# A change to a kernel

A Trainium2 kernel in Tile. Each change is traced through the code before it is run; then its result is given, and at the end why.

## The inputs

From the reference program:

~~~python
D_MODEL = 1024
BATCH = 1
SEQ = 256
DEPTH = 1
GRID_W = 64
CTX_LEN = 256
A_HEADS = 8
A_HEAD_DIM = 64
D_A = A_HEADS * A_HEAD_DIM
LORA_W = 64
LORA_A = 64
LORA_G = 128
B_HEADS = 8
B_HEAD_DIM = 64
D_B = B_HEADS * B_HEAD_DIM
WIN_H = 8
WIN_W = 16
N_EXPERTS = 16
N_GROUPS = 4
EXPERTS_PER_GROUP = N_EXPERTS // N_GROUPS
TOP_K = 2
D_EXPERT = 512
RMS_EPS = 1e-6
GN_EPS = 64e-5
IN_SPLITS = (D_A, D_A, D_A, 2 * LORA_W, 2 * LORA_A, LORA_G, D_B, D_B, D_B, D_MODEL, D_MODEL)
IN_COLS = sum(IN_SPLITS)
IN_OFFSETS = tuple(int(o) for o in np.cumsum(IN_SPLITS)[:-1])
DEPTH_2 = 2
HEAD_DIM = 64
POOL_WIDTH = D_MODEL // 4
POOL_WINDOWS = (2, 4, 8, 16)
N_POOL_GROUPS = len(POOL_WINDOWS)
POOL_GC = POOL_WIDTH // N_POOL_GROUPS
ATTN_WIDTH = D_MODEL - POOL_WIDTH
N_ATTN_HEADS = ATTN_WIDTH // HEAD_DIM
DIL_PATTERNS = ((128, 1), (512, 4), (2048, 16))
HEADS_PER_PATTERN = N_ATTN_HEADS // len(DIL_PATTERNS)
ROT_DIM = HEAD_DIM // 4
ROPE_THETA = 500000.0
BLK = 128
PLE_DIM = 256
def setup_inputs(seed=0):
    out = dict(first_inputs(seed))
    for name, value in second_inputs(seed + 1).items():
        if name != "x":
            out[name + "_2"] = value
    return out
def setup_inputs(seed=0):
    import zlib
    import numpy as np
    out = dict(_drawn_inputs(seed))
    spreads = {}
    factors = {'rw_w_lora_b': 5.422,
     'rw_k_k': 2.828,
     'rw_k_a': 3.783,
     'rw_ln_g': 3.91,
     'rw_ln_b': 7.392,
     'na_q_g': 8.0,
     'na_k_g': 8.0,
     'na_rpb': 3.584,
     'norm1_2': 5.631,
     'pool_scale_2': 5.9,
     'norm2_2': 8.029,
     'norm3_2': 200.0,
     'final_norm_2': 21.448,
     'p_2': 4.937,
     'w_gate_2': 7.021,
     'w_ple_2': 4.935}
    for name, (base, spread) in spreads.items():
        noise = np.random.default_rng([zlib.crc32(name.encode()), seed]).standard_normal(out[name].shape)
        drawn = base * np.exp(spread * noise) if base else spread * noise
        out[name] = jnp.asarray(drawn.astype(out[name].dtype))
    for name, factor in factors.items():
        out[name] = (out[name] * factor).astype(out[name].dtype)
    return out
~~~

## The kernel

This version passes the check below. Parts that the changes do not touch are left out, as marked.

~~~python
import math
from contextlib import ExitStack
import concourse.bass as bass
import concourse.tile as tile
from concourse import mybir
from concourse._compat import with_exitstack
F32 = mybir.dt.float32
F32R = mybir.dt.float32r
F16 = mybir.dt.float16
I32 = mybir.dt.int32
AF = mybir.ActivationFunctionType
ALU = mybir.AluOpType
AX = mybir.AxisListType
PSUM = bass.MemoryType.PSUM
D = 1024
T = 256
P = 128
KD = D // P
CDEC = math.exp(-0.5)
# ... lines 20 to 25 stand in the diff
        'moe_w1', 'moe_w3', 'moe_w2', 'p_2', 'positions_2', 'norm1_2', 'w_in_2', 'pool_w_2',
        'pool_scale_2', 'w_out_2', 'norm2_2', 'w_up_2', 'w_down_2', 'norm3_2', 'w_gate_2', 'w_ple_2',
        'final_norm_2']
_OUTS = [((1, 256, 1024), 'float32')]
# ... lines 30 to 36 stand in the diff
    while live:
        for g in list(live):
            if g[0] <= n:
                try:
                    next(g[1])
                except StopIteration:
                    live.remove(g)
        n += 1
class Pair:
    def __init__(self, hi, lo):
        self.hi, self.lo = hi, lo
    def __getitem__(self, ix):
        return Pair(self.hi[ix], self.lo[ix])
class Kernel:
# ... lines 51 to 54 left out
    def pool(self, st, name, bufs=1, **kw):
        return st.enter_context(self.tc.tile_pool(name=name, bufs=bufs, reuse_waits="tile", **kw))
    def psum(self, st, n=4):
# ... lines 58 to 62 left out
    def bank(self, tag="mm", bufs=None, dtype=F32, name="mm"):
        return self.ps.tile([P, 512], dtype, tag=tag, bufs=bufs or self.nbanks, name=name)
    def rsqrt(self, y, x, pool, shape):
# ... lines 66 to 69 left out
        v.tensor_scalar(t.bitcast(I32), x.bitcast(I32), 1, None, op0=ALU.arith_shift_right)
        v.tensor_scalar(u.bitcast(I32), t.bitcast(I32), -1.0, float(0x5f3759df), op0=ALU.mult, op1=ALU.add)
        if shape[1] == 1:
            v.tensor_scalar(t, x, -0.5, None, op0=ALU.mult)
        for i in range(3):
            if shape[1] == 1:
# ... lines 76 to 81 left out
    def mm3(self, out, l, r, start, stop, **kw):
        mm = self.nc.tensor.matmul
        mm(out, l.hi, r.hi, start=start, stop=False, **kw)
        mm(out, l.hi, r.lo, start=False, stop=False, **kw)
        mm(out, l.lo, r.hi, start=False, stop=stop, **kw)
# ... lines 87 to 93 stand in the diff
        nc.vector.tensor_tensor(lo, src, hi.bitcast(F32), op=ALU.subtract)
        return Pair(hi, lo)
# ... lines 96 to 119 stand in the diff
    def transpose8(self, src, dst_fn, nk=KD, tag="mm", bufs=None):
        for k0 in range(0, nk, 4):
            n = min(4, nk - k0)
            b = self.bank(tag, bufs)
            for j in range(n):
                self.nc.tensor.transpose(b[:, j * P:(j + 1) * P], src[:, (k0 + j) * P:(k0 + j + 1) * P], self.ident)
            dst_fn(k0, n, b[:, :n * P].rearrange("p (k t) -> p k t", t=P))
    def constants(self):
        nc, c = self.nc, self.keep
        self.ones = c.tile([P, 1], F32, name="ones")
        nc.gpsimd.memset(self.ones, 1.0)
        self.ident = c.tile([P, P], F32, name="ident")
        nc.gpsimd.memset(self.ident, 1.0)
        nc.gpsimd.affine_select(self.ident, self.ident, pattern=[[-1, P]], compare_op=ALU.is_equal, fill=0.0,
                                base=0, channel_multiplier=1)
# ... lines 135 to 147 left out
        at = {}
        for name, src, n in plan:
# ... lines 150 to 157 left out
        self.col = {k: self.cols[:, s:s + n] for k, (s, n) in at.items()}
# ... lines 159 to 165 left out
    def modulation(self, q):
# ... lines 167 to 169 left out
        for h in range(2):
            raw = self.wp[0].tile([P, 4, 512], F32, tag="wr", name="wr", bufs=3)
# ... lines 172 to 176 left out
        row = self.tmp.tile([2, 512], F32, tag="mrow", name="mrow", bufs=1)
# ... lines 178 to 184 left out
    def modulation_rest(self, pool):
# ... lines 186 to 193 left out
        for q in range(4, 12):
            acc = pool.tile([P, 512], F32, tag="mra", name="mra", bufs=1)
            for k in range(8):
                raw = pool.tile([P, 512], F32, tag="mr", name="mr", bufs=3)
# ... lines 198 to 219 left out
        row = pool.tile([32, P], F32, tag="mra", name="frow", bufs=1)
# ... lines 221 to 239 left out
        tiles = [pool.tile([P, 512], F32, tag=n, name="gf", bufs=b) for n, b in (("mr", 3),) * 3 + (("mra", 1),)]
# ... lines 241 to 265 left out
        src = [pool.tile([P, 2, D], F32, name=n) for n in ("xin", "cin")]
        for s, n in enumerate(("x", "ctx")):
            nc.sync.dma_start(src[s], a[n][0].rearrange("(s p) d -> p s d", p=P))
        raw = pool.tile([P, KD, 2, 256], F32, name="hraw")
# ... lines 270 to 304 left out
    def proj_tokens(self, src, c0, n, tiles, evac, nk=KD):
        banks = [self.bank() for _ in tiles]
# ... lines 307 to 315 left out
        for _ in self.proj_tokens(src, c0, 512, [xT[:, :, t * P:(t + 1) * P] for t in range(2)], evac):
            pass
    def proj_features(self, src, c0, nblk, parts, evac, nk=KD):
        banks = [self.bank() for _ in range(nblk)]
# ... lines 320 to 337 left out
        nc.gpsimd.iota(ti, pattern=[[0, P]], base=0, channel_multiplier=1)
        nc.gpsimd.iota(si, pattern=[[1, P]], base=0, channel_multiplier=0)
        cell = [c]
        f = lambda n: cell[0].tile([P, P], F32, name=n)
        tt, ts = nc.vector.tensor_tensor, nc.vector.tensor_scalar
# ... lines 343 to 346 left out
        ts(pf, ti, 0.0, None, op0=ALU.add)
        ts(sf, si, 0.0, None, op0=ALU.add)
        self.cum = {}
        for d, (ge_i, ge_e, half) in enumerate(((ALU.is_ge, ALU.is_gt, ALU.is_lt), (ALU.is_le, ALU.is_lt, ALU.is_ge))):
# ... lines 351 to 358 left out
        for j, (mul, add) in enumerate(((1.0, -63.0), (1.0, -64.0), (-1.0, 64.0), (-1.0, 63.0))):
            ts(self.off[:, j:j + 1], pf[:, 0:1], mul * -0.5 * CDEC, add * -0.5 * CDEC, op0=ALU.mult, op1=ALU.add)
            ts(self.offn[:, j:j + 1], pf[:, 0:1], mul * 0.5 * CDEC, add * 0.5 * CDEC, op0=ALU.mult, op1=ALU.add)
        self.half = c.tile([P, 2, 2], F32, name="half")
# ... lines 363 to 366 left out
        for d, (st, inc) in enumerate(((ALU.is_gt, ALU.is_ge), (ALU.is_lt, ALU.is_le))):
# ... lines 368 to 406 left out
    def bc(self, pool, src, name, n=512):
# ... lines 408 to 463 left out
        mm = nc.tensor.matmul
        tt, stt = nc.vector.tensor_tensor, nc.vector.scalar_tensor_tensor
# ... lines 466 to 476 left out
        nc.scalar.activation(th, ba, AF.Tanh, scale=0.5)
# ... lines 478 to 496 left out
        def turn(src, dst):
            b = self.bank()
            for p in range(2):
                nc.tensor.transpose(b[:, p * P:(p + 1) * P], src[:, p * P:(p + 1) * P], self.ident)
            nc.scalar.activation(dst, b[:, 0:256].rearrange("p (a t) -> p a t", a=2), AF.Copy)
# ... lines 502 to 510 left out
        stt(u, tha, 1.0, kk, op0=ALU.add, op1=ALU.mult)
# ... lines 512 to 517 left out
        tt(kh, u, pinv, op=ALU.mult)
# ... lines 519 to 527 left out
        mm, tt = nc.tensor.matmul, nc.vector.tensor_tensor
# ... lines 529 to 532 left out
        half = (slice(0, 64), slice(64, 128))
# ... lines 534 to 537 left out
        st = 2 // nj
# ... lines 539 to 603 left out
    def solve(self, s, d, mk, rr, rq):
        nc, pool = self.nc, self.rp
        mm, tt = nc.tensor.matmul, nc.vector.tensor_tensor
        half = (slice(0, 64), slice(64, 128))
# ... lines 608 to 610 left out
        col = lambda h: slice(64 * h, 64 * h + 64)
# ... lines 612 to 624 left out
        mm(bz, self.id16, i8, start=True, stop=False, skip_group_check=True)
# ... lines 626 to 669 left out
        for j in range(4):
            mm(bz[:, j * P:(j + 1) * P], tT[:, j, :], rq[:, :, j, :], start=(j == 0), stop=False, skip_group_check=True)
        nc.scalar.activation(z0, bz, AF.Copy)
        tt(rr, rr, bv, op=ALU.subtract)
# ... lines 674 to 679 left out
        for j in range(4):
            mm(bz[:, j * P:(j + 1) * P], tT[:, j, :], rq[:, :, j, :], start=False, stop=True, skip_group_check=True)
        nc.scalar.activation(rr, bv, AF.Copy)
        yield
    def rwkv(self, gates, rest):
        units = [(i, d, g) for i in range(4) for d, g in ((0, 0), (1, 0), (0, 1), (1, 1))]
# ... lines 686 to 696 stand in the diff
        self.yaT = Pair(*(self.zp.tile([P, 4, 256], F32R, tag=f"tl{n}", name=f"yaT{n}") for n in "wa"))
        h3 = lambda ap: ap.rearrange("p (h n) -> p h n", n=64)
        b3 = lambda s, k: s[:, :, None].to_broadcast([P, k, 64])
        def norm(t, g):
            fs = slice(256 * g, 256 * g + 256)
            y, w = self.zp.tile([P, 512], F32, tag=("wlb", "alb")[t] + str(g), name="yn").rearrange("p (a n) -> a p n", a=2)
            by = self.spare()
            for p in range(2):
                nc.tensor.transpose(by[:, p * P:(p + 1) * P], self.y[t][:, 256 * g + p * P:256 * g + (p + 1) * P],
                                    self.ident)
# ... lines 707 to 709 left out
            nc.vector.tensor_reduce(mu, h3(by), axis=AX.X, op=ALU.add)
# ... lines 711 to 720 left out
        def turn(t, g, y):
            b = self.spare()
            for p in range(2):
                nc.tensor.transpose(b[:, p * P:(p + 1) * P], y[:, p * P:(p + 1) * P], self.ident)
            self.split_into(self.yaT[:, 2 * g:2 * g + 2, t * P:(t + 1) * P],
                            b[:, 0:256].rearrange("p (k t) -> p k t", k=2))
        todo = [norm(1, 0), norm(0, 0)]
# ... lines 728 to 736 left out
    def split_into(self, dst, src):
        self.nc.scalar.activation(dst.hi, src, AF.Copy)
        self.nc.vector.tensor_tensor(dst.lo, src, dst.hi.bitcast(F32), op=ALU.subtract)
    def na_inputs(self):
        nc, w = self.nc, self.a["w_in"][0]
        tt, ts = nc.vector.tensor_tensor, nc.vector.tensor_scalar
        gq, gk = self.ni.tile([P, 1], F32, name="gq"), self.ni.tile([P, 1], F32, name="gk")
        for g, src in ((gq, "na_q_g"), (gk, "na_k_g")):
            for h in range(2):
                nc.scalar.dma_start(g[64 * h:64 * h + 64, :], self.a[src].rearrange("a n -> n a"))
        ts(gq, gq, 0.125, None, op0=ALU.mult)
# ... lines 748 to 764 left out
        def turn(z, dstT, gain, i):
            self.transpose8(z, lambda k0, n, bb: nc.scalar.activation(
                dstT[:, k0:k0 + n, i * P:(i + 1) * P], bb, AF.Copy, scale=gain), 4, "nn", 2)
        todo = []
        yield from self.proj_tokens(w, 1920, 512, self.tokens(2), normed(self.qT, gq))
        for _ in self.proj_tokens(w, 2432, 512, self.tokens(4), normed(self.kT, gk)):
# ... lines 771 to 773 left out
        for _ in self.proj_tokens(w, 2944, 512, self.tokens(4),
                                  lambda i, b: nc.scalar.activation(self.vb[i], b, AF.Copy)):
# ... lines 776 to 778 left out
    def gates(self, pool):
        nc, w = self.nc, self.a["w_in"][0]
        for q in range(8):
            b = self.bank("gg", 1)
            for k2 in range(4):
                raw = pool.tile([P, 2, 256], F32, tag="wr", name="wr", bufs=3)
# ... lines 785 to 801 left out
                raw = pool.tile([P, 2, 256], F32, tag="wr", name="wr", bufs=3)
# ... lines 803 to 833 left out
        ts, tt = nc.vector.tensor_scalar, nc.vector.tensor_tensor
# ... lines 835 to 838 left out
        nc.gpsimd.iota(ki, pattern=[[1, 64]], base=0, channel_multiplier=0, allow_small_or_imprecise_dtypes=True)
# ... lines 840 to 842 left out
        ts(ji, ji, 0.0, 48.0, op0=ALU.max, op1=ALU.min)
        ts(m, ki, ji, None, op0=ALU.subtract)
        ts(m2, m, 16.0, None, op0=ALU.is_lt)
        ts(m, m, 0.0, None, op0=ALU.is_ge)
        tt(m, m, m2, op=ALU.mult)
# ... lines 848 to 850 left out
    def na(self):
        nc, pool = self.nc, self.tmp
        ts, tt = nc.vector.tensor_scalar, nc.vector.tensor_tensor
# ... lines 854 to 871 left out
        def turn(s, p, q, t):
            if t == 0:
                out["pt", p, q] = pool.tile([P, 4, 256], F32, tag="npt", name="npt", bufs=2)
            pt = out["pt", p, q]
            self.transpose8(s, lambda k0, n, bb: nc.scalar.activation(
                pt[:, k0:k0 + n, t * P:(t + 1) * P], bb, AF.Copy), 4, "nn", 2)
# ... lines 878 to 887 left out
        todo = []
# ... lines 889 to 902 left out
    def merge(self, out):
        nc, a = self.nc, self.a
        tt, stt = nc.vector.tensor_tensor, nc.vector.scalar_tensor_tensor
        next(out)
        ws = [self.weights(a["proj_a"][0][:, q * 512:(q + 1) * 512], 512) for q in range(2)]
        banks = [self.bank() for _ in range(4)]
        def product(q, ks):
            for j in range(4):
                o = banks[2 * q + j // 2][:, 256 * (j % 2):256 * (j % 2) + 256]
                for k in ks:
                    self.mm3(o, ws[q][:, k, j * P:(j + 1) * P], self.yaT[:, k, :], start=(k == 0 and j % 2 == 0),
                             stop=(k == 3), skip_group_check=True)
        for q in range(2):
            product(q, (0, 1))
        for _ in out:
# ... lines 918 to 923 left out
        for q in range(2):
            product(q, (2, 3))
            for j in range(2):
                u = self.gp.tile([P, 512], F32, tag=f"y{j}", name="mu2")
                js = slice(4 * q + 2 * j, 4 * q + 2 * j + 2)
                stt(u, fl(self.gt[:, js, :]), 1.0, banks[2 * q + j], op0=ALU.add, op1=ALU.mult)
                tt(u, u, fl(self.gt[:, 8 + js.start:8 + js.stop, :]), op=ALU.add)
                nc.scalar.activation(fl(mT.hi[:, js, :]), u, AF.Copy)
                nc.gpsimd.tensor_tensor(fl(mT.lo[:, js, :]), u, fl(mT.hi[:, js, :].bitcast(F32)), op=ALU.subtract)
        self.rbank = self.spare()
        self.norm_next(self.fac[:, 8:16], self.rt.tile([P, 8, 256], F32, name="h2raw"))
        def done(t, n, b):
            u = self.gp.tile([P, 512], F32, tag=f"y{t}", name="mo")
            c = slice(n * 512, (n + 1) * 512)
            tt(u, b, m2row[:, c], op=ALU.mult)
# ... lines 939 to 944 stand in the diff
        self.lg = self.rt.tile([P, 2, 16], F32, name="lg")
        for t in range(2):
            stt(self.lg[:, t], self.rbank[:, t * 16:t * 16 + 16], self.rs[t], self.rsh, op0=ALU.mult, op1=ALU.add)
    def router_inputs(self, pool):
        nc = self.nc
        b = self.spare()
        for k in range(8):
            nc.tensor.matmul(b[:, 0:16], self.fac[:, 16 + k:17 + k].to_broadcast([P, P]), self.rw[:, k, :],
                             start=(k == 0), stop=(k == 7))
        self.rsh = pool.tile([P, 16], F32, name="rsh")
        nc.scalar.activation(self.rsh, b[:, 0:16], AF.Copy)
    def router(self, pool):
        nc, a = self.nc, self.a
        tt, ts, stt = nc.vector.tensor_tensor, nc.vector.tensor_scalar, nc.vector.scalar_tensor_tensor
        tl = lambda n, w=16: pool.tile([P, 2, w], F32, name=n)
        sc, sel, pr, gs, g1, ing = tl("sc"), tl("sel"), tl("pr", 24), tl("gs", 4), tl("g1", 1), tl("ing", 4)
        nc.scalar.activation(sc, self.lg, AF.Tanh, scale=0.5)
        stt(sel, sc, 0.5, self.rbh[:, None, :].to_broadcast([P, 2, 16]), op0=ALU.mult, op1=ALU.add)
        ts(sc, sc, 0.5, 0.5, op0=ALU.mult, op1=ALU.add)
# ... lines 964 to 970 left out
        nc.gpsimd.iota(desc, pattern=[[-1, 16]], base=16, channel_multiplier=0, allow_small_or_imprecise_dtypes=True)
# ... lines 972 to 980 left out
        tt(s4, s4, ib, op=ALU.min)
        o1, o2 = tl("o1"), tl("o2")
        first_max(o1, sel, 16)
        stt(sel, o1, NEG, sel, op0=ALU.mult, op1=ALU.add)
        first_max(o2, sel, 16)
        tt(o1, o1, o2, op=ALU.add)
        gate = tl("gate")
        tt(gate, sc, o1, op=ALU.mult)
        nc.vector.tensor_reduce(g1[:, :, 0], gate, axis=AX.X, op=ALU.add)
        nc.vector.reciprocal(g1, g1)
        tt(gate, gate, g1.to_broadcast([P, 2, 16]), op=ALU.mult)
        return gate, o1
    def moe(self, st):
        nc = self.nc
        tt, ts, stt = nc.vector.tensor_tensor, nc.vector.tensor_scalar, nc.vector.scalar_tensor_tensor
        mm = nc.tensor.matmul
        rows = self.pool(st, "rows")
        scrow, shrow, self.m5row = (rows.tile([P, D], F32, name=n) for n in ("scrow", "shrow", "m5row"))
        for i, row in enumerate((scrow, shrow, self.m5row)):
            self.factor_row(row, i + 1)
        pool = self.pool(st, "moe")
        h = Pair(pool.tile([P, 2, D], F32R, name="h2h"), pool.tile([P, 2, D], F32R, name="h2l"))
        for t in range(2):
            xn = self.rt.tile([P, D], F32, tag="xn", name="xn", bufs=2)
            for n in range(2):
                c = slice(512 * n, 512 * n + 512)
                nc.gpsimd.tensor_tensor(xn[:, c], self.x[:, t, c], scrow[:, c], op=ALU.mult)
            nc.scalar.activation(xn, xn, AF.Copy, scale=self.rs[t])
            nc.gpsimd.tensor_tensor(xn, xn, shrow, op=ALU.add)
# ... lines 1010 to 1022 stand in the diff
        mm(b[:, 16:32], ones, mask[:, 0], start=True, stop=False)
        mm(b[:, 16:32], tri, mask[:, 1], start=False, stop=True)
        place = pool.tile([P, 2, 16], F32, name="place")
        placer = pool.tile([P, 2, 16], F32R, name="placer")
# ... lines 1027 to 1127 stand in the diff
        out = []
        for i in range(2):
            for c, n in ((256, 512), (768, 256), (1024, 512), (1536, 256), (1792, 512), (2304, 256), (0, 256)):
                out += self.blocks(a["w_in_2"][i], c, n)
            for n in range(2):
                out += self.blocks(a["w_out_2"][i], 512 * n, 512)
            for f in range(9):
                if f < 8:
                    out += self.blocks(a["w_up_2"][i], 512 * f, 512)
                if f:
                    for n in range(2):
                        out += self.blocks(a["w_down_2"][i][(f - 1) * 512:f * 512], 512 * n, 512, 4)
            for n in range(2):
                out += self.blocks(a["w_ple_2"][i], 512 * n, 512, 2)
                out += self.blocks(a["w_gate_2"][i], 512 * n, 512)
# ... lines 1143 to 1260 stand in the diff
    def second_rotary(self, w):
        nc, a, c = self.nc, self.a, self.keep
        ts, tt, stt = nc.vector.tensor_scalar, nc.vector.tensor_tensor, nc.vector.scalar_tensor_tensor
        pi = w.tile([P, 2], I32, name="posi")
        with nc.allow_non_contiguous_dma("256 positions"):
            nc.gpsimd.dma_start(pi, a["positions_2"][0].rearrange("(t p) -> p t", p=P))
        pf = w.tile([P, 2], F32, name="posf")
        ts(pf, pi, 0.0, None, op0=ALU.add)
        ang, r, q, n = (w.tile([P, 2, 8], F32, name=x) for x in ("ang", "rred", "qred", "nrev"))
        ni = w.tile([P, 2, 8], I32, name="ni")
        for i in range(8):
            ts(ang[:, :, i], pf, float(500000.0 ** (-2.0 * i / 16)), None, op0=ALU.mult)
        ts(ni, ang, 1.0 / (2 * math.pi), None, op0=ALU.mult)
        ts(n, ni, 0.0, None, op0=ALU.add)
# ... lines 1275 to 1284 left out
        tt(q, q, r, op=ALU.max)
        ts(q, q, -1.0, math.pi / 2, op0=ALU.mult, op1=ALU.add)
        nc.scalar.activation(self.cos, q, AF.Sin)
    def second_masks(self, w):
        nc, c = self.nc, self.bc2
        ts, tt = nc.gpsimd.tensor_scalar, nc.gpsimd.tensor_tensor
        iota = lambda out, pattern, base, mul: nc.gpsimd.iota(out, pattern=pattern, base=base, channel_multiplier=mul,
                                                              allow_small_or_imprecise_dtypes=True)
# ... lines 1293 to 1295 left out
        nc.gpsimd.iota(pi, pattern=[[0, 1]], base=0, channel_multiplier=1)
# ... lines 1297 to 1351 left out
        raw = xT[:, ks, t * P:(t + 1) * P] if plain else self.ly.tile([P, 4, P], F32, tag="xraw", name="xraw", bufs=2)
        nc.vector.tensor_tensor(raw, b, g, op=ALU.mult)
# ... lines 1354 to 1372 left out
    def halves(self, src, lT, done, first=None):
        tiles = [lT[:, :, t * P:(t + 1) * P] for t in range(2)]
# ... lines 1375 to 1397 left out
        ts, tt = nc.vector.tensor_scalar, nc.vector.tensor_tensor
        xT, w = self.xT, a["w_in_2"][i]
        tiles = [xT[:, :, t * P:(t + 1) * P] for t in range(2)]
# ... lines 1401 to 1429 left out
        def turn(dst, o):
            for t in range(2):
                for q in range(2):
                    yield
                    b = self.bank("nn")
                    for j in range(3):
                        c = o + 128 * (3 * q + j)
                        nc.tensor.transpose(b[:, j * P:(j + 1) * P], zqk[t][:, c:c + P], self.ident)
                    nc.scalar.activation(dst[:, 3 * q:3 * q + 3, t * P:(t + 1) * P],
                                         b[:, 0:384].rearrange("p (k t) -> p k t", k=3), AF.Copy)
# ... lines 1440 to 1500 left out
        pts, bo, rest = {}, [], {}
# ... lines 1502 to 1539 left out
        tt, stt = nc.vector.tensor_tensor, nc.vector.scalar_tensor_tensor
        xT = self.xT
        acc = [[self.bank("nn") for n in range(2)] for t in range(2)]
        state = {}
        def up(f):
            banks = [self.bank() for _ in range(2)]
            for h in range(2):
                wt = self.weights(a["w_up_2"][i][h * 512:(h + 1) * 512, f * 512:(f + 1) * 512], 512)
                for j in range(4):
                    o = banks[j // 2][:, 256 * (j % 2):256 * (j % 2) + 256]
                    for k in range(4):
                        self.mm3(o, wt[:, k, j * P:(j + 1) * P], xT[:, 4 * h + k, :],
                                 start=(h == 0 and k == 0 and j % 2 == 0), stop=(h == 1 and k == 3), skip_group_check=True)
                    self.tick()
            hd = state[f] = Pair(pool.tile([P, 4, 256], F32R, tag="fh", name="fh", bufs=2),
                                 pool.tile([P, 4, 256], F32R, tag="fl", name="fl", bufs=2))
            for j in range(2):
                u = pool.tile([P, 512], F32, tag="fu", name="fu", bufs=2)
                nc.scalar.activation(u, banks[j], AF.Relu)
                tt(u, u, u, op=ALU.mult)
                d = hd[:, 2 * j:2 * j + 2, :]
                self.split_into(Pair(d.hi.rearrange("p a t -> p (a t)"), d.lo.rearrange("p a t -> p (a t)")), u)
        def down(f):
            hd = state.pop(f)
            for n in range(2):
                wt = self.weights(a["w_down_2"][i][f * 512:(f + 1) * 512, n * 512:(n + 1) * 512], 512)
                for t in range(2):
                    for k in range(4):
                        self.mm3(acc[t][n], hd[:, k, t * P:(t + 1) * P], wt[:, k, :], start=(f == 0 and k == 0),
                                 stop=(f == 7 and k == 3))
                    self.tick()
                    if f == 7:
                        o = self.x[:, t, n * 512:(n + 1) * 512]
                        stt(o, acc[t][n], r2[:, t:t + 1], o, op0=ALU.mult, op1=ALU.add)
                        self.updated(t, n)
# ... lines 1575 to 1586 left out
        stt = nc.vector.scalar_tensor_tensor
# ... lines 1588 to 1595 left out
        state = {}
# ... lines 1597 to 1624 left out
    for _ in gen:
        pass
@with_exitstack
def body(ctx, tc, a, out, dbg=None):
# ... lines 1629 to 1642 left out
        pair = lambda p, n: Pair(*(p.tile([P, 8, 256], F32R, tag=n + i, name=n + i) for i in "hl"))
        hl = pair(hp, "hl")
# ... lines 1645 to 1679 left out
        k.wp = [new(ctx, n, side="right") for n in ("wr", "wh", "wl")]
# ... lines 1681 to 1714 left out
    arrays, args = {}, {}
# ... lines 1716 to 1725 left out
~~~

## The check

Each version is built for the chip and then run in the instruction-level simulator with its race detector on. The run must end, and the outputs must be finite and agree with the reference within bounds. A version can fail by a data race, a semaphore race, a deadlock, NaN or inf, wrong values, a read of memory that it has not written, or a refusal by the build. The simulator fills memory that was never written with NaN and refuses most reads of bytes that still belong to an earlier tile. Tile gives a tile its slot at its first write; tiles of one tag take their slots in the order in which the code first writes them, while other ready work may be reordered; a deadlock over slots is found when the kernel is built.

## Change 1, to the kernel above

~~~diff
--- before.py
+++ after.py
@@ -20,6 +20,7 @@
 RMS_EPS = 1e-6
 GN_EPS = 64e-5
 NEG = -1.0e30
+SLOT = 64
 _INS = ['x', 'c', 'ctx', 'c_ctx', 'mod_w', 'mod_b', 'norm1_g', 'norm2_g', 'w_in', 'rw_w0', 'rw_w_lora_b',
         'rw_a0', 'rw_a_lora_b', 'rw_g_lora_b', 'rw_k_k', 'rw_k_a', 'rw_r_k', 'rw_ln_g', 'rw_ln_b',
         'na_q_g', 'na_k_g', 'na_rpb', 'proj_a', 'proj_b', 'w_out', 'router_w', 'router_bias',
@@ -30,7 +31,6 @@
 SLOTS = 3
 LEAD = 7
 ORDER = (0, 2, 1)
-MORE = 0
 def turns(gens):
     n = 0
     live = list(gens)
@@ -87,7 +87,7 @@
     def split(self, pool, src, shape, tag, bufs=None):
         nc = self.nc
         kw = {} if bufs is None else {"bufs": bufs}
-        ph, pl = pool if isinstance(pool, list) else (pool, pool)
+        ph, pl = pool[:2] if isinstance(pool, list) else (pool, pool)
         hi = ph.tile(shape, F32R, tag=tag + "h", name=tag + "h", **kw)
         lo = pl.tile(shape, F32R, tag=tag + "l", name=tag + "l", **kw)
         nc.scalar.activation(hi, src, AF.Copy)
@@ -96,24 +96,53 @@
     def plan(self, pieces, ahead=2, raws=3):
         self.todo, self.raw, self.ready = list(pieces), [], []
         self.ahead, self.raws = ahead, raws
+        self.held = [0] * len(self.wp)
+        self.turn = 0
+        self.used = []
         self.advance()
+    def room(self, i):
+        return self.held[i] < (self.ahead + 1 if i in (1, 2) else self.raws)
     def advance(self):
-        while self.todo and len(self.raw) < self.raws:
-            src, kt, n = self.todo.pop(0)
-            raw = self.wp[0].tile([P, kt, n], F32, tag="wr", name="wr", bufs=self.raws)
+        while self.todo:
+            src, kt, n = self.todo[0][:3]
+            whole = len(self.todo[0]) > 3
+            i = self.turn if whole else 0
+            if not self.room(i):
+                break
+            self.todo.pop(0)
+            self.held[i] += 1
+            if whole:
+                self.turn = (i + 1) % len(self.wp)
+            raw = self.wp[i].tile([P, kt, n], F32R if i in (1, 2) else F32, tag=("wr", "wh", "wl", "wx")[i], name="wr",
+                                  bufs=self.ahead + 1 if i in (1, 2) else self.raws)
+            raw = raw.bitcast(F32) if i in (1, 2) else raw
             self.nc.sync.dma_start(raw, src.rearrange("(k p) n -> p k n", p=P))
-            self.raw.append((self.key(src), raw, [P, kt, n]))
+            self.raw.append((self.key(src), raw, [P, kt, n], i, whole))
+    def release(self):
+        for i in self.used:
+            self.held[i] -= 1
+        self.used = []
     def prepare(self):
-        while self.raw and len(self.ready) <= self.ahead:
-            key, raw, shape = self.raw.pop(0)
+        self.release()
+        while self.raw and not self.raw[0][4] and self.room(1) and self.room(2):
+            key, raw, shape, _, _ = self.raw.pop(0)
             self.ready.append((key, self.split(self.wp[1:], raw, shape, "w", bufs=self.ahead + 1)))
+            self.held[0] -= 1
+            for i in (1, 2):
+                self.held[i] += 1
             self.advance()
+    def direct(self, src):
+        key, raw, _, i, whole = self.raw.pop(0)
+        assert whole and not self.ready and key == self.key(src), (key, self.key(src))
+        self.used.append(i)
+        return raw
     def key(self, src):
         return str(src.tensor.name), str(src.offset), str(src.ap)
     def weights(self, src, n, kt=4):
         self.prepare()
         key, w = self.ready.pop(0)
         assert key == self.key(src), (key, self.key(src))
+        self.used += [1, 2]
         return w
     def blocks(self, w, c0, n, nk=KD):
         return [(w[h * P:min(h + 4, nk) * P, c0:c0 + n], min(4, nk - h), n) for h in range(0, nk, 4)]
@@ -686,11 +715,7 @@
         self.started = set()
         state = {}
         gens = [(s * LEAD, self.rwkv_slot(s, units[s::SLOTS], state, self.y)) for s in range(SLOTS)]
-        def more(n):
-            for _ in range(n):
-                next(gates)
-                yield
-        turns(gens + [(0, gates), (0, more(MORE)), (0, rest)])
+        turns(gens + [(0, gates), (0, rest)])
     def rwkv_out(self):
         nc = self.nc
         tt, ts = nc.vector.tensor_tensor, nc.vector.tensor_scalar
@@ -939,6 +964,8 @@
             tt(self.x[:, t, c], self.x[:, t, c], u, op=ALU.add)
             self.updated(t, n)
         self.halves(a["w_out"][0], mT, done)
+        self.prepare()
+        self.advance()
         while self.later:
             self.tick()
         self.rs = [self.rstd(t, self.rt) for t in range(2)]
@@ -1010,13 +1037,15 @@
             nc.scalar.activation(h.hi[:, t], xn, AF.Copy)
             nc.gpsimd.tensor_tensor(h.lo[:, t], xn, h.hi[:, t].bitcast(F32), op=ALU.subtract)
         gate, mask = self.router(pool)
-        tri, ones, row = (pool.tile([P, P], F32, name=n) for n in ("tri", "onesq", "slots"))
+        tri, ones = (pool.tile([P, P], F32, name=n) for n in ("tri", "onesq"))
+        row = pool.tile([P, T], F32, name="slots")
         col = pool.tile([P, 1], F32, name="slot")
         idr = pool.tile([P, P], F32R, name="idr")
         nc.gpsimd.memset(ones, 1.0)
-        nc.gpsimd.iota(row, pattern=[[1, P]], base=0, channel_multiplier=0, allow_small_or_imprecise_dtypes=True)
+        nc.gpsimd.iota(row, pattern=[[1, T]], base=0, channel_multiplier=0, allow_small_or_imprecise_dtypes=True)
         nc.gpsimd.iota(col, pattern=[[0, 1]], base=0, channel_multiplier=1, allow_small_or_imprecise_dtypes=True)
-        ts(tri, row, col, None, op0=ALU.is_gt)
+        ts(tri, row[:, 0:P], col, None, op0=ALU.is_gt)
+        ts(col[SLOT:P], col[SLOT:P], -float(SLOT), None, op0=ALU.add)
         nc.vector.tensor_copy(idr, self.ident)
         b = self.bank("mn")
         mm(b[:, 0:16], tri, mask[:, 0], start=True, stop=True)
@@ -1027,101 +1056,108 @@
         stt(place, b[:, 0:32].rearrange("p (t e) -> p t e", t=2), 1.0, mask, op0=ALU.add, op1=ALU.mult)
         ts(place, place, -1.0, None, op0=ALU.add)
         nc.vector.tensor_copy(placer, place)
-        most, more = pool.tile([1, 1], F32, name="most"), pool.tile([1, 1], I32, name="more")
+        left, more = pool.tile([1, 16], I32, name="left"), pool.tile([1, 1], I32, name="more")
         b = self.bank("mn")
         mm(b[:, 0:16], ones, mask[:, 0], start=True, stop=False)
         mm(b[:, 0:16], ones, mask[:, 1], start=False, stop=True)
-        nc.vector.tensor_reduce(most, b[0:1, 0:16], axis=AX.X, op=ALU.max)
-        ts(more, most, -128.0, 0.0, op0=ALU.add, op1=ALU.max)
+        ts(left, b[0:1, 0:16], -float(SLOT), 0.0, op0=ALU.add, op1=ALU.max)
+        nc.vector.tensor_reduce(more, left, axis=AX.X, op=ALU.max)
         self.rst.close()
         self.bc2 = self.pool(self.late, "bc2", side="right")
         self.ly = self.lys[0]
         pool = self.pool(st, "moe2")
-        args = (pool, h, gate, place, placer, idr, row, col)
-        main = self.experts(*args)
+        args = (pool, h, gate, place, placer, idr)
+        main = self.experts(*args, row, col)
         next(main)
-        left = nc.values_load(more, min_val=0, max_val=T)
-        with self.tc.If(left > 0):
-            self.overflow(*args)
+        with self.tc.If(nc.values_load(more, min_val=0, max_val=T - SLOT) > 0):
+            for e in range(16):
+                with self.tc.If(nc.values_load(left[:, e:e + 1], min_val=0, max_val=T - SLOT) > 0):
+                    self.overflow(e, *args, row)
         for _ in main:
             pass
-    def overflow(self, pool, h, gate, place, placer, idr, row, col):
+    def overflow(self, e, pool, h, gate, place, placer, idr, row):
         nc, a = self.nc, self.a
         tt, ts, stt = nc.vector.tensor_tensor, nc.vector.tensor_scalar, nc.vector.scalar_tensor_tensor
         mm = nc.tensor.matmul
-        ts(row, row, 128.0, None, op0=ALU.add)
-        ts(col, col, 128.0, None, op0=ALU.add)
-        acc = [[self.bank("ma", 4) for n in range(2)] for t in range(2)]
-        sel = pool.tile([P, 2, 2, P], F32R, tag="pick", name="pick", bufs=2)
-        hg = pool.tile([P, 8, 2, 256], F32R, tag="hg", name="hg", bufs=2)
-        gs = pool.tile([P, 2], F32, tag="gsl", name="gsl", bufs=2)
-        one = lambda tag, dt=F32R, n=1: pool.tile([P, 512], dt, tag=tag, name=tag, bufs=n)
-        def product(b, lhs, src):
-            for k in range(len(lhs)):
-                raw = one("hu", F32, 2)
-                nc.sync.dma_start(raw, src[k * P:(k + 1) * P])
-                w = Pair(one("yh0"), one("yl0"))
-                self.split_into(w, raw)
-                self.mm3(b, lhs[k], w, start=(k == 0), stop=(k == len(lhs) - 1))
-        for e in range(16):
+        n = T - SLOT
+        parts = ((0, P), (P, n))
+        sel = pool.tile([P, 2, n], F32R, tag="pick", name="pick", bufs=2)
+        hg = pool.tile([P, 8, n], F32, tag="hg", name="hg", bufs=2)
+        gs, col = (pool.tile([P, 2], F32, tag=g, name=g, bufs=2) for g in ("gsl", "osl"))
+        for t in range(2):
+            ts(sel[:, t], row[:, SLOT:T], place[:, t, e:e + 1], None, op0=ALU.is_equal)
+        b = self.bank("mn")
+        for i, (s0, s1) in enumerate(parts):
+            o = slice(0, s1 - s0)
+            nc.gpsimd.iota(col[:, i:i + 1], pattern=[[0, 1]], base=SLOT + s0, channel_multiplier=1,
+                           allow_small_or_imprecise_dtypes=True)
+            for t in range(2):
+                mm(b[o, i:i + 1], sel[:, t, s0:s1].bitcast(F32), gate[:, t, e:e + 1], start=(t == 0), stop=(t == 1))
+            nc.scalar.activation(gs[o, i:i + 1], b[o, i:i + 1], AF.Copy)
+        for k in range(8):
             b = self.bank("mn")
+            for i, part in enumerate((h.hi, h.lo)):
+                for t in range(2):
+                    mm(b[:, 0:n], part[:, t, k * P:(k + 1) * P], sel[:, t], start=(i == t == 0), stop=(i == t == 1))
+            nc.vector.tensor_copy(hg[:, k], b[:, 0:n])
+        def weights(src):
+            raw = pool.tile([P, 512], F32, tag="hT", name="hT", bufs=2)
+            nc.sync.dma_start(raw, src)
+            return raw
+        up = [[self.bank("ma", 4) for _ in range(2)] for _ in range(2)]
+        for k in range(8):
+            for s, w in enumerate(("moe_w1", "moe_w3")):
+                raw = weights(a[w][0, e][k * P:(k + 1) * P])
+                for m in range(4):
+                    mm(up[s][m // 2][:, 256 * (m % 2):256 * (m % 2) + n], raw[:, m * P:(m + 1) * P], hg[:, k],
+                       start=(k == 0 and m % 2 == 0), stop=(k == 7), skip_group_check=True)
+        hd = pool.tile([P, 4, n], F32, tag="hd", name="hd", bufs=1)
+        for m in range(4):
+            b1, b3 = (up[s][m // 2][:, 256 * (m % 2):256 * (m % 2) + n] for s in range(2))
+            nc.scalar.activation(hd[:, m], b1, AF.Tanh, scale=0.5)
+            stt(hd[:, m], hd[:, m], 1.0, b1, op0=ALU.add, op1=ALU.mult)
+            stt(hd[:, m], hd[:, m], 0.5, b3, op0=ALU.mult, op1=ALU.mult)
+        b = self.bank("mn")
+        for t in range(2):
+            mm(b[:, t * P:(t + 1) * P], placer[:, t, e:e + 1].to_broadcast([P, P]), idr, start=True, stop=True)
+        back = [pool.tile([P, 256], F32R, tag="back", name="back", bufs=2) for _ in range(2)]
+        for i in range(2):
+            ts(back[i], b[:, 0:256], col[:, i:i + 1], None, op0=ALU.is_equal)
+        for q in range(2):
+            c = slice(512 * q, 512 * q + 512)
+            bs = [self.bank("mm", 2) for _ in parts]
+            for m in range(4):
+                raw = weights(a["moe_w2"][0, e][m * P:(m + 1) * P, c])
+                for b, (s0, s1) in zip(bs, parts):
+                    mm(b[0:s1 - s0], hd[:, m, s0:s1], raw, start=(m == 0), stop=(m == 3))
+            y = []
+            for i, (s0, s1) in enumerate(parts):
+                o, g = slice(0, s1 - s0), gs[0:s1 - s0, i:i + 1]
+                hi, lo = (pool.tile([P, 512], F32R, tag=f"y{x}{i}", name="yh", bufs=1)[o] for x in "hl")
+                nc.scalar.activation(hi, bs[i][o], AF.Copy, scale=g)
+                stt(lo, bs[i][o], g, hi.bitcast(F32), op0=ALU.mult, op1=ALU.subtract)
+                y += [(i, o, hi), (i, o, lo)]
             for t in range(2):
-                ts(sel[:, t, 0, :], row, place[:, t, e:e + 1], None, op0=ALU.is_equal)
-            for t in range(2):
-                mm(b[:, 0:1], sel[:, t, 0, :].bitcast(F32), gate[:, t, e:e + 1], start=(t == 0), stop=(t == 1))
-            nc.scalar.activation(gs[:, 0:1], b[:, 0:1], AF.Copy)
-            for k in range(8):
                 b = self.bank("mn")
-                for i, part in enumerate((h.hi, h.lo)):
-                    for t in range(2):
-                        mm(b[:, P * i:P * i + P], part[:, t, k * P:(k + 1) * P], sel[:, t, 0, :], start=(t == 0),
-                           stop=(t == 1))
-                nc.vector.tensor_copy(hg[:, k, :, 0:P], b[:, 0:256].rearrange("p (i c) -> p i c", i=2))
-            lhs = [Pair(hg[:, k, 0, 0:P], hg[:, k, 1, 0:P]) for k in range(8)]
-            b1, b3 = (self.bank("mm", 2) for _ in range(2))
-            product(b1, lhs, a["moe_w1"][0, e])
-            product(b3, lhs, a["moe_w3"][0, e])
-            u = one("hu", F32, 2)
-            nc.scalar.activation(u, b1, AF.Tanh, scale=0.5)
-            stt(u, u, 1.0, b1, op0=ALU.add, op1=ALU.mult)
-            stt(u, u, 0.5, b3, op0=ALU.mult, op1=ALU.mult)
-            hd = Pair(pool.tile([P, 4, P], F32R, tag="hdh", name="hdh", bufs=2),
-                      pool.tile([P, 4, P], F32R, tag="hdl", name="hdl", bufs=2))
-            self.transpose8(u, lambda k0, n, b: self.split_into(hd, b), 4, "mn")
-            b = self.bank("mn")
-            for t in range(2):
-                mm(b[:, t * P:(t + 1) * P], placer[:, t, e:e + 1].to_broadcast([P, P]), idr, start=True, stop=True)
-            back = pool.tile([P, 256], F32R, tag="back", name="back", bufs=2)
-            ts(back, b[:, 0:256], col, None, op0=ALU.is_equal)
-            for n in range(2):
-                b = self.bank("mn")
-                product(b, [hd[:, k, :] for k in range(4)], a["moe_w2"][0, e][:, n * 512:(n + 1) * 512])
-                y = Pair(one("yh1"), one("yl1"))
-                nc.scalar.activation(y.hi, b, AF.Copy, scale=gs[:, 0:1])
-                stt(y.lo, b, gs[:, 0:1], y.hi.bitcast(F32), op0=ALU.mult, op1=ALU.subtract)
-                for t in range(2):
-                    mm(acc[t][n], back[:, t * P:(t + 1) * P], y.hi, start=(e == 0), stop=False)
-                    mm(acc[t][n], back[:, t * P:(t + 1) * P], y.lo, start=False, stop=(e == 15))
-        for t in range(2):
-            for n in range(2):
-                self.add_experts(pool, acc, t, n)
-        ts(row, row, -128.0, None, op0=ALU.add)
-        ts(col, col, -128.0, None, op0=ALU.add)
-    def add_experts(self, pool, acc, t, n):
+                for j, (i, o, part) in enumerate(y):
+                    mm(b, back[i][o, t * P:(t + 1) * P], part, start=(j == 0), stop=(j == 3))
+                self.add_experts(pool, b, t, q)
+    def add_experts(self, pool, b, t, n):
         tt = self.nc.vector.tensor_tensor
         c = slice(n * 512, (n + 1) * 512)
         u = pool.tile([P, 512], F32, tag="hu", name="hu", bufs=2)
-        tt(u, acc[t][n], self.m5row[:, c], op=ALU.mult)
+        tt(u, b, self.m5row[:, c], op=ALU.mult)
         tt(self.x[:, t, c], self.x[:, t, c], u, op=ALU.add)
     def expert_pieces(self):
         a = self.a
         out = []
-        for e in range(17):
-            if e < 16:
-                out += self.blocks(a["moe_w1"][0, e], 0, 512) + self.blocks(a["moe_w3"][0, e], 0, 512)
-            if e:
-                for n in range(2):
-                    out += self.blocks(a["moe_w2"][0, e - 1], 512 * n, 512, 4)
+        for g in range(9):
+            es = (2 * g, 2 * g + 1)
+            if g < 8:
+                out += [(a[w][0, e][512 * h:512 * h + 512], 4, 512, 1) for w in ("moe_w1", "moe_w3") for h in range(2)
+                        for e in es]
+            if g:
+                out += [(a["moe_w2"][0, e - 2][:, 512 * n:512 * n + 512], 4, 512, 1) for n in range(2) for e in es]
         return out
     def layer_pieces(self):
         a = self.a
@@ -1143,118 +1179,122 @@
         return out
     def experts(self, pool, h, gate, place, placer, idr, row, col):
         nc, a = self.nc, self.a
-        tt, ts, stt = nc.vector.tensor_tensor, nc.vector.tensor_scalar, nc.vector.scalar_tensor_tensor
+        ts, stt = nc.vector.tensor_scalar, nc.vector.scalar_tensor_tensor
         mm = nc.tensor.matmul
+        half = (slice(0, SLOT), slice(SLOT, P))
         state = {}
         def choose(g):
-            sel = pool.tile([P, 2, 2, P], F32R, tag="pick", name="pick", bufs=2)
+            sel = pool.tile([P, 2, 2, SLOT], F32R, tag="pick", name="pick", bufs=2)
             for t in range(2):
                 for j in range(2):
-                    ts(sel[:, t, j, :], row, place[:, t, 2 * g + j:2 * g + j + 1], None, op0=ALU.is_equal)
-            hg = pool.tile([P, 8, 2, 256], F32R, tag="hg", name="hg", bufs=2)
-            gs = pool.tile([P, 2], F32, tag="gsl", name="gsl", bufs=2)
+                    ts(sel[:, t, j, :], row[:, 0:SLOT], place[:, t, 2 * g + j:2 * g + j + 1], None, op0=ALU.is_equal)
+            hg = pool.tile([P, 8, P], F32, tag="hg", name="hg", bufs=2)
+            gs = pool.tile([P, 1], F32, tag="gsl", name="gsl", bufs=2)
             state["g", g] = sel, hg, gs
         def gates(g):
-            sel, hg, gs = state["g", g]
+            sel, _, gs = state["g", g]
             b = self.bank("mn")
-            for j in range(2):
+            for j, r in enumerate(half):
                 for t in range(2):
-                    mm(b[:, j:j + 1], sel[:, t, j, :].bitcast(F32), gate[:, t, 2 * g + j:2 * g + j + 1],
+                    mm(b[r, 0:1], sel[:, t, j, :].bitcast(F32), gate[:, t, 2 * g + j:2 * g + j + 1],
                        start=(t == 0), stop=(t == 1))
-            nc.scalar.activation(gs, b[:, 0:2], AF.Copy)
-        def gather(g, k):
+            nc.scalar.activation(gs, b[:, 0:1], AF.Copy)
+        def gather(g, q):
             sel, hg, _ = state["g", g]
             b = self.bank("mn")
-            for i, part in enumerate((h.hi, h.lo)):
-                for t in range(2):
-                    mm(b[:, 256 * i:256 * i + 256], part[:, t, k * P:(k + 1) * P],
-                       sel[:, t].rearrange("p j c -> p (j c)"), start=(t == 0), stop=(t == 1))
-            o = hg[:, k].rearrange("p i c -> p (i c)")
-            if k % 2:
+            for k in range(4):
+                c = slice((4 * q + k) * P, (4 * q + k + 1) * P)
+                for i, part in enumerate((h.hi, h.lo)):
+                    for t in range(2):
+                        mm(b[:, k * P:(k + 1) * P], part[:, t, c], sel[:, t].rearrange("p j c -> p (j c)"),
+                           start=(i == t == 0), stop=(i == t == 1))
+            o = hg[:, 4 * q:4 * q + 4].rearrange("p k c -> p (k c)")
+            if q:
                 nc.vector.tensor_copy(o, b)
             else:
                 nc.scalar.activation(o, b, AF.Copy)
-        def up(e, s, h_, b):
-            _, hg, _ = state["g", e // 2]
-            j = slice(P * (e % 2), P * (e % 2) + P)
-            w = (a["moe_w1"], a["moe_w3"])[s][0, e]
-            wt = self.weights(w[h_ * 512:(h_ + 1) * 512, :], 512)
+        def product(b, lT, k0, ws, start, stop):
             for k in range(4):
-                q = 4 * h_ + k
-                self.mm3(b, Pair(hg[:, q, 0, j], hg[:, q, 1, j]), wt[:, k, :], start=(q == 0), stop=(q == 7))
-        def hidden(e, b1, b3):
+                for w, r in zip(ws, half):
+                    mm(b[r], lT[:, k0 + k, r], w[:, k, :], start=(start and k == 0), stop=(stop and k == 3))
+            self.release()
+            self.advance()
+        def up(g, s, h_, b):
+            ws = [self.direct(a[("moe_w1", "moe_w3")[s]][0, 2 * g + j][h_ * 512:(h_ + 1) * 512]) for j in range(2)]
+            product(b, state["g", g][1], 4 * h_, ws, h_ == 0, h_ == 1)
+        def hidden(g, b1, b3):
             u = pool.tile([P, 512], F32, tag="hu", name="hu", bufs=2)
             nc.scalar.activation(u, b1, AF.Tanh, scale=0.5)
             stt(u, u, 1.0, b1, op0=ALU.add, op1=ALU.mult)
             stt(u, u, 0.5, b3, op0=ALU.mult, op1=ALU.mult)
-            state["u", e] = u
-        def turn(e):
-            u = state.pop(("u", e))
-            hd = Pair(pool.tile([P, 4, P], F32R, tag="hdh", name="hdh", bufs=2),
-                      pool.tile([P, 4, P], F32R, tag="hdl", name="hdl", bufs=2))
-            self.transpose8(u, lambda k0, n, b: self.split_into(hd, b), 4, "mn")
-            state["h", e] = hd
-        def spread(e):
+            state["u", g] = u
+        def turn(g):
+            u = state.pop(("u", g))
+            hT = state["h", g] = pool.tile([P, 4, P], F32, tag="hT", name="hT", bufs=2)
+            self.transpose8(u, lambda k0, n, b: nc.scalar.activation(hT, b, AF.Copy), 4, "mn")
+        def spread(g):
             b = self.bank("mn")
             for t in range(2):
-                mm(b[:, t * P:(t + 1) * P], placer[:, t, e:e + 1].to_broadcast([P, P]), idr, start=True, stop=True)
+                for j, r in enumerate(half):
+                    mm(b[r, t * P:(t + 1) * P], placer[:, t, 2 * g + j:2 * g + j + 1].to_broadcast([P, SLOT]), idr,
+                       start=True, stop=True)
             back = pool.tile([P, 256], F32R, tag="back", name="back", bufs=2)
             ts(back, b[:, 0:256], col, None, op0=ALU.is_equal)
-            state["b", e] = back
-        def down(e, n):
-            hd = state["h", e]
-            wt = self.weights(a["moe_w2"][0, e][:, n * 512:(n + 1) * 512], 512)
+            state["b", g] = back
+        def down(g, n):
+            ws = [self.direct(a["moe_w2"][0, 2 * g + j][:, n * 512:(n + 1) * 512]) for j in range(2)]
             b = self.bank("mn")
-            for k in range(4):
-                self.mm3(b, hd[:, k, :], wt[:, k, :], start=(k == 0), stop=(k == 3))
-            gs = state["g", e // 2][2][:, e % 2:e % 2 + 1]
+            product(b, state["h", g], 0, ws, True, True)
+            gs = state["g", g][2]
             y = Pair(pool.tile([P, 512], F32R, tag=f"yh{n}", name="yh", bufs=1),
                      pool.tile([P, 512], F32R, tag=f"yl{n}", name="yl", bufs=1))
             nc.scalar.activation(y.hi, b, AF.Copy, scale=gs)
             stt(y.lo, b, gs, y.hi.bitcast(F32), op0=ALU.mult, op1=ALU.subtract)
             state["y", n] = y
-        def scatter(e, n):
-            back, y = state["b", e], state["y", n]
+        def scatter(g, n):
+            back, y = state["b", g], state["y", n]
             for t in range(2):
-                mm(acc[t][n], back[:, t * P:(t + 1) * P], y.hi, start=(e == 0), stop=False)
-                mm(acc[t][n], back[:, t * P:(t + 1) * P], y.lo, start=False, stop=(e == 15))
+                mm(acc[t][n], back[:, t * P:(t + 1) * P], y.hi, start=(g == 0), stop=False)
+                mm(acc[t][n], back[:, t * P:(t + 1) * P], y.lo, start=False, stop=(g == 7))
         choose(0)
-        for k in range(8):
-            gather(0, k)
+        for q in range(2):
+            gather(0, q)
         yield
         acc = [[self.bank("ma", 4) for n in range(2)] for t in range(2)]
-        for e in range(17):
-            g = e // 2 + 1
-            if e < 16:
-                if e % 2 == 0 and g < 8:
-                    choose(g)
+        for g in range(9):
+            if g < 8:
+                if g < 7:
+                    choose(g + 1)
                 banks = [self.bank("mm", 2) for _ in range(2)]
-            for s in range(2):
-                for h_ in range(2):
-                    if e < 16 and g < 8:
-                        gather(g, 4 * (e % 2) + 2 * s + h_)
-                    if s == 1 and h_ == 0 and 0 < e:
-                        spread(e - 1)
-                    if e < 16:
-                        up(e, s, h_, banks[s])
-                    if s == 0 and e > 1:
-                        scatter(e - 2, h_)
-                if e < 16 and s == 0 and e % 2 == 0:
-                    gates(g - 1)
-            if e == 1:
+                for s in range(2):
+                    for h_ in range(2):
+                        up(g, s, h_, banks[s])
+                        if s == 0 and g > 1:
+                            scatter(g - 2, h_)
+                        if s == 1 and g < 7:
+                            gather(g + 1, h_)
+                    if s == 0:
+                        gates(g)
+                        if g:
+                            spread(g - 1)
+                hidden(g, *banks)
+            if g == 1:
                 self.second_masks(self.lys[0].tile([P, 8, 256], F32R, tag="xTh", name="cmask", bufs=1).bitcast(F32))
-            if e < 16:
-                hidden(e, *banks)
-            if 0 < e:
-                down(e - 1, 0)
-                down(e - 1, 1)
-            if e < 16:
-                turn(e)
+            if g:
+                down(g - 1, 0)
+                down(g - 1, 1)
+            if g < 8:
+                turn(g)
+            if g == 7:
+                for n in range(2):
+                    scatter(6, n)
+                spread(7)
+        self.prepare()
         self.norm_next(self.col["norm1_2"][:, 0:8])
         for n in range(2):
-            scatter(15, n)
+            scatter(7, n)
             for t in range(2):
-                self.add_experts(pool, acc, t, n)
+                self.add_experts(pool, acc[t][n], t, n)
                 self.updated(t, n)
         while self.later:
             self.tick("mn")
~~~

### Trace

1. Hunks in order.
- `SLOT = 64` added, `MORE` and `more()` removed.
- `split` takes `pool[:2]`.
- `plan/advance/prepare`: counters `held`, `turn`, `used`. Whole pieces are DMA'd round-robin into tags wr, wh, wl (wx). `direct` hands out unsplit fp32 weights.
- `merge`: extra `prepare(); advance()`.
- `moe`: `row` [P,256]; `col[64:128] -= 64`; `left` I32 [1,16]; `more`; nested `If` with `values_load`.
- `overflow(e)`: one expert, 192 slots; tags pick, hg, gsl, osl, hT, hd, back, yh/yl; banks mn, ma, mm.
- `add_experts` takes a bank. `expert_pieces` yields whole pieces by expert pair.
- `experts`: two experts in 64-slot partition halves; fp32 matmuls into `b[r]`; new loop over g = 0..8.

2. Does the piece order match the `direct` assert? The plan for g gives w1 h0 (e0,e1), w1 h1, w3 h0, w3 h1, then w2 of pair g−1 for n0 and n1. The loop consumes `up(g,0,0)`, `up(g,0,1)`, `up(g,1,0)`, `up(g,1,1)`, `down(g-1,0)`, `down(g-1,1)`. For g=8 only w2 of experts 14 and 15. The slices `[512*h:512*h+512]` and `[:, 512*n:...]` are the same expressions on both sides, so the keys agree.

3. Is `self.raw` filled before the first `direct`? `advance` breaks only on `not room(i)`. After the last `weights` of `halves`, `used=[1,2]`. The added `prepare()` releases those two, stops at a whole piece through `not self.raw[0][4]`, and `advance()` fills every pool that has room. With three pools of three slots that is up to nine pieces. Each `product` releases two and, until the tail of the stream, loads two. `ready` was drained by the w_out calls, so `not self.ready` holds. The `plan` call and the length of `self.wp` are left out.

4. Can the slot counters overrun `bufs`? `held[i]` rises at allocation. It falls at `held[0] -= 1` after `split`, and at `release()` after the matmuls of `product` or at the next `prepare`. `merge` holds two pairs from `weights` with `ahead+1 = 3` slots. The second `weights` call there releases the first pair's count early: held falls to 2 while `ws[0]` is still live, and a further split is traced into a fourth tile. The old condition `len(ready) <= ahead` traced the same number of splits: after pop, ready 2, refilled to 3 on the next call. The counts are equal, and that split waits for `ws[0]`'s readers, which need none of it. No cycle there.

5. Tail of the stream: at g=8, `advance` loads non-whole layer pieces into pool 0 only. `self.prepare()` after the loop splits them once `raw[0]` is no longer whole. Consistent.

6. Weights across the `If`: the prefetch DMAs of step 3 are traced before the block, and their readers come after it. `overflow` loads its weights into tag hT (bufs 2) and never touches `wp`. No wait on those slots arises inside the block.

7. Tiles live across the `If`: `choose(0)` holds `hg` (1 of 2) and `sel` (1 of 2; `gates(0)` reads it later). Its `gs` has no write yet and therefore no slot. Each `overflow(e)` takes one pick, one hg, one gsl, one osl and two back, all read to the end inside its own block, so the next expert reuses them. `acc` on "ma" is allocated after the `yield`, so the four `up` banks are free.

8. Main-loop lifetimes.
- `sel` of g is last read in `gates(g)` and `choose(g+2)` comes one trip later.
- `gs(g)` is written in trip g and read by `down(g)` in trip g+1, so gs(g) and gs(g+1) are live: 2 of 2.
- `back(g-1)` is written in trip g after s=0. `scatter(g-1)` reads it at s=0 of trip g+1, and `scatter(g-2)` precedes `spread(g-1)`.
- At g=7: `scatter(5)`, `spread(6)`, `down(6)`, `scatter(6)`, `spread(7)`. At g=8: `down(7)`, then `scatter(7)`. Trips 2..7 cover pairs 0..5, so all eight pairs are scattered once, `start` at 0 and `stop` at 7.
- `y` (bufs 1): `scatter(g-2)` precedes `down(g-1)`; at the end `scatter(6)` precedes `down(7)`.

9. PSUM written-bits. The Trainium skill, "PSUM — Partial Sum Buffer", states that a start clears bits over the bank on only the quadrants the matmul writes. In `product`, `b[0:64]` and `b[64:128]` are disjoint quadrants, each started at k=0, so the interleaved groups are independent. In `gather`, each k group finishes its four matmuls before the next start, and the data stays. In overflow's `up`, `start` comes only at m even, k=0, and the odd m overwrites clear bits at columns 256..447. In overflow's gate bank, column 0 is copied out before part 1 starts on partitions 0..63. All writes use K=128 except the last product of overflow.

10. That product: `mm(b, back[i][o, ...], part)` with i=1 has K=64 on rows 0..63, following K=128 matmuls into the same bank. Both start at row 0, so this is not two row tiles of one tiling mode. Matmuls complete in program order by the Trainium skill, "TensorE: Matmul & The Clock Gate". Unwritten `gs[64:128,1]` and `bs[1][64:128]` are excluded by `o`.

11. Values. `col` is p for p<64 and p−64 above, matching `spread`, which puts expert 2g's places in the lower half and 2g+1's in the upper. Unselected tokens have place −1 and match nothing. Places of 64 and above go to overflow, whose `row[:, 64:256]` and iota bases 64 and 192 cover 64..255. The mean load is 512/16 = 32, so overflow may run for some experts. hi+lo is summed in PSUM, giving fp32 `hg`.

12. Operand legality. `ts(col[64:128], ...)` starts on a quadrant boundary. The F32R tiles are bitcast to F32 before the DMA, so source and destination dtypes agree and no cast is asked of the sync queue. `up` and `product` multiply F32 by F32. `left` is written by VectorE from PSUM into I32 in SBUF, and `tensor_reduce` max runs on small integers. The one new form in doubt is `spread`: `mm(b[r, ...], placer...to_broadcast([P, SLOT]), idr)`, float32r operands with an output starting at partition 64. The PSUM page of the Trainium skill records that float32r matmuls force col_grp=0xf, all four column groups. A tile position must match the output's start partition, and here that is column 64 with 64 columns. A forced full column group does not describe that position. The fp32 matmuls into `b[64:128]` in `gates` and `product` are unaffected, and overflow's float32r outputs all start at partition 0.

13. Weighing. Slots, bits, order and values close. What remains is the float32r matmul to partitions 64..127 in `spread(0)`, traced on every build and met before any run, with the nested `If` blocks a lesser doubt. The forecast is a refusal by the build, held with moderate confidence, since no printed line shows the builder's check.

Verdict before the run: the build refuses it (chance of passing: 42 in 100).

### Result

The version deadlocked.

~~~text
DeadlockException: Deadlock detected!
Tile wr_13015 (needed by I-13016, InstDMACopy from kernel.py::119) is waiting for a slot of tag 'wr' (without tag= or offset=, a tile's tag is its name) of pool 'wr' (bufs=3); all of that tag's slots are held by wr_7942, wr_8245, wr_8251.
Tile wr_13017 (needed by I-13018, InstDMACopy from kernel.py::119) is waiting for a slot of tag 'wh' of pool 'wh' (bufs=3); all of that tag's slots are held by wr_8241, wr_8247, wr_8253.
Tile wr_13027 (needed by I-13028, InstDMACopy from kernel.py::119) is waiting for a slot of tag 'wl' of pool 'wl' (bufs=3); all of that tag's slots are held by wr_8243, wr_8249, wr_8255.
Tile pick_8497 (needed by I-8481, BassTileConditionalBlock from kernel.py::1072) is waiting for a slot of tag 'pick' (without tag= or offset=, a tile's tag is its name) of pool 'moe2' (bufs=2); only 1 of that tag's slots is held (by pick_8424), but this control-flow block can't start until as many are free as its body uses.
If the tiles on a line above must be live at the same time, raise bufs= for their tag or give some of them another tag.
  line 1762, in kernel: with _tile.TileContext(nc) as tc:
~~~

## Trying a fix

The last line of the message names the fault: the outer `If` at line 1072 needs two free `pick` slots, and `choose(0)` holds one (pick_8424) until `gates(0)`, traced after the block. Step 7 counted one slot per expert, but the outer body contains sixteen `overflow(e)` calls, each creating a `pick`, so both of its slots are asked for. The old `overflow` created `sel` and `hg` once, before its loop; the change moved them into each call. `hg` has the same shape: gather(0) fills one of two, and `up` reads it afterwards. The wr, wh and wl lines follow from this, since the nine prefetched pieces are read after the block. Overflow therefore needs separate slots for both; raising `bufs` on a shared tag could raise the block's demand too.

~~~diff
--- before.py
+++ after.py
@@ -1082,6 +1082,6 @@
         n = T - SLOT
         parts = ((0, P), (P, n))
-        sel = pool.tile([P, 2, n], F32R, tag="pick", name="pick", bufs=2)
-        hg = pool.tile([P, 8, n], F32, tag="hg", name="hg", bufs=2)
+        sel = pool.tile([P, 2, n], F32R, tag="opick", name="opick", bufs=1)
+        hg = pool.tile([P, 8, n], F32, tag="ohg", name="ohg", bufs=1)
         gs, col = (pool.tile([P, 2], F32, tag=g, name=g, bufs=2) for g in ("gsl", "osl"))
         for t in range(2):
~~~

The block now asks for one `opick` and one `ohg`, which nothing outside holds; `gsl` has no write before the block. One buffer suffices because each expert finishes reading inside its own nested block. These tags take 17920 bytes per partition instead of 15360, still far below the 36864 of the earlier kernel's `pick` and `hg`. The main risk is a later fault not yet reached, such as the partition-64 matmuls in `spread`, so passing is likely but not assured. Chance of passing: 75 in 100.

The patched version was refused by the build.

~~~text
DOES NOT COMPILE: (Matmult: I-13149)Source Kernel "kernel:"File "kernel.py",line 1239 [INTERNAL_ERROR] [NCC_IXCG864] ISA check failed
 6# 0x00005578AFAFD59B in bin/walrus_driver
[cut]
~~~

### A second try, on top of the first

The first fault is gone: no slot is reported any more, and a second fault that it hid now shows. The build refuses Matmult I-13149 at line 1239, which counts to the `mm` of `spread`; the message is cut after the stack. That is the form doubted in step 12: `placer` and `idr` are float32r, and for `j` = 1 the output starts at partition 64, a position that the forced four column groups do not describe. The change set it off by writing `b[r]` per half, where the old `spread` wrote all 128 partitions. The fp32 matmuls of `gates` and `product` use the same halves and are not named. `place` and `self.ident` hold the same values in fp32. No other printed float32r matmul of the change starts above partition 0.

~~~diff
--- before.py
+++ after.py
@@ -1237,5 +1237,5 @@
             for t in range(2):
                 for j, r in enumerate(half):
-                    mm(b[r, t * P:(t + 1) * P], placer[:, t, 2 * g + j:2 * g + j + 1].to_broadcast([P, SLOT]), idr,
+                    mm(b[r, t * P:(t + 1) * P], place[:, t, 2 * g + j:2 * g + j + 1].to_broadcast([P, SLOT]), self.ident,
                        start=True, stop=True)
             back = pool.tile([P, 256], F32R, tag="back", name="back", bufs=2)
~~~

Both operands of `spread` become fp32, as in `gates`, so the float32r column-group restriction no longer applies; `router_inputs` already uses a broadcast fp32 stationary operand. Places are small integers multiplied by an identity, so `back` still compares exactly with `col`. No tile is added, and `placer` and `idr` remain in use by `overflow`. A fault that only the simulator can show, for example in values or races, is still possible after a refused build; passing is likely. Chance of passing: 83 in 100.

The patched version passed the check.

The passing run confirms that fp32 operands cure the refusal in `spread`, since only the dtype changed. It does not show that `j` = 1 was the refused half, an inference, and the patched version was not run on a chip. Both patches cure their faults: nothing of the change is given up except the float32r operands of `spread` and a second buffer for overflow's `sel` and `hg`. The `ohg` line was never tested alone. The dtype of `self.fac`, which the second try took as fp32 in `router_inputs`, stands in left-out lines.

## Why change 1 failed

The first message states the rule, here for a tag whose tiles in the block are all created inside it: a control-flow block starts only when as many slots of a tag are free as its whole body uses, so the tiles of nested blocks that run in turn still count together, up to the `bufs` of their tag. Sixteen `pick` tiles use both slots, while sixteen `opick` tiles use only the one that their tag has. Before the change one allocation ahead of the expert loop kept that demand at one slot. The second fault is that the build refused the float32r matmul of `spread`, which writes a 64-row output per half; the earlier `spread` wrote all 128 partitions. That the forced four column groups are the reason is an inference, since the message reports only a failed ISA check.

On a chip. The build stops while the instructions are being ordered, so no program exists and nothing reaches a chip.

The trace in hindsight. Step 7 stood on the first fault and closed it wrongly: "all read to the end inside its own block, so the next expert reuses them". The reuse itself is possible, as the single `opick` slot shows. The error was to assume that a block needs only the slots live at one moment. The diff showed the risk: allocations once made outside `for e in range(16)` became sixteen per tag inside one outer `If`. Step 13's claim that slots close took over that error, and it called the nested `If` blocks a lesser doubt although the outer one was where the build stopped first.

Steps 12 and 13 were right about the matmul in `spread`, and the forecast of a refusal came true once the deadlock was cured. The PSUM page mentions the forced col_grp where it describes cleared bits; the refusal was an inference from it, and the run bore out the refusal but not its reason.

Step 6 holds: the waits on the weight slots are consequences. Step 3 called the length of `self.wp` left out, but `k.wp = [new(ctx, n, side="right") for n in ("wr", "wh", "wl")]` is printed, and three pools of three slots agree with the nine holders.

To carry over. For each tag that the body of a `tc.If` uses, count the slots that the whole body takes, which is its number of tiles but no more than `bufs`, against the slots left free by tiles written before the block, not used in it and read after it. A tag shared across that boundary with a slot held can keep the block from starting. A deadlock can also hide a refusal by the build, so a doubt about an operand's form stays open until a build gets that far.
